# Mixed attention, convolution and pooling layer with output projection and LayerNorm

A Trainium2 kernel in Tile, and a series of changes to it. Each change is traced through the code, then its result is given.

Each large product is done by a seven-product block scheme, and `mm3` multiplies operands split into a high and a low F32R part on the TensorEngine. The first pass loads and mixes four weight blocks for each of 28 pairs in `w1` tiles and stores partial results in DRAM. The second pass streams the remaining weights through `next_w`. Every third `tick()` pops one slot of the `side` queue, whose steps run attention, convolution, pooling and the gates beside the matmuls. `out_product` and a last loop over `ys4` then form the output projection, to which the residual and LayerNorm are applied; recorded tile accesses and the slot counts of each tag order the work.

## The inputs

The reference program's inputs, by name, type and shape:

~~~text
x: float32 [1, 1024, 2048]
w_in: float32 [1, 2048, 7176]
b_f: float32 [1, 8]
conv_w: float32 [1, 3, 512]
pool_w: float32 [1, 4, 128, 128]
pool_scale: float32 [1, 512]
w_out: float32 [1, 2048, 2048]
ln_g: float32 [1, 2048]
ln_b: float32 [1, 2048]
~~~

## The kernel

This version passes the check below.

~~~python
from collections import deque
from contextlib import ExitStack
import concourse.bass as bass
import concourse.tile as tile
from concourse import mybir
from concourse._compat import with_exitstack
from concourse.masks import make_identity
F32 = mybir.dt.float32
F32R = mybir.dt.float32r
AF = mybir.ActivationFunctionType
ALU = mybir.AluOpType
AX = mybir.AxisListType
P = 128
D = 2048
S = 1024
KT = D // P
NH = 8
NST = S // P
H = S // 2
WINDOWS = (2, 4, 8, 16)
LN_EPS = 1e-5
ALPHA = 2.0 ** 0.25
SCALE = 128.0 ** -0.5
MASKED = -3.0e38
KH = KT // 2
N_PAIRS = 28
WARM_UP = 8
EARLY = 8
ALWAYS = {"xa": (4, 8), "xb": (4, 8), "xc": (4, 8), "wr": (2, 4), "wh": (4, 3)}
FIRST = {"xd": (4, 8), "c": (4, 4), "w1": (4, 9), "h1": (4, 4)}
ROWS = {"pc": (4, 7), "qk": (4, 4)}
SECOND = {"v": (4, 3), "t": (2, 11), "m": (2, 5), "pt": (4, 3)}
THIRD = {"ys": (4, 5), "gb": (4, 4), "st": (2, 6)}
def pair_roles():
    conv = [[("conv", g), ("gate", g)] for g in range(4)]
    pool = [("pool", g) for g in range(4)]
    between = conv + [pool[:2], pool[2:3], pool[3:], []]
    return [role for h in range(NH) for role in [("vg", h), ("qk", h)] + between[h]]
@with_exitstack
def layer(ctx: ExitStack, tc: tile.TileContext, xt, x, wp, wf, b_f, conv_w, pool_w, pool_scale,
          w_out, ln_g, ln_b, out):
    nc = tc.nc
    const = ctx.enter_context(tc.tile_pool(name="const", bufs=1))
    ps = ctx.enter_context(tc.tile_pool(name="ps", bufs=1, space=bass.MemoryType.PSUM))
    dr = ctx.enter_context(tc.tile_pool(name="dr", bufs=1, space=bass.MemoryType.DRAM))
    n_names = [0]
    def nm(s):
        n_names[0] += 1
        return f"{s}_{n_names[0]}"
    pools, bufs, open_pools = {}, {}, []
    def enter(name, tags):
        pool = tc.tile_pool(name=name, bufs=1, reuse_waits="tile")
        open_pools.append(pool)
        entered = pool.__enter__()
        for tag, (_, n) in tags.items():
            pools[tag], bufs[tag] = entered, n
        return entered
    def leave():
        open_pools.pop().__exit__(None, None, None)
    def tile_of(shape, dtype, name, tag):
        return pools[tag].tile(shape, dtype, tag=tag, bufs=bufs[tag], name=nm(name))
    def f4(name, tag):
        return tile_of([P, S], F32, name, tag)
    def hl(name, tag):
        return tile_of([P, 2, H], F32R, name, tag)
    def half(name, tag):
        return tile_of([P, H], F32, name, tag)
    enter("always", ALWAYS)
    enter("first", FIRST)
    def bank(tag):
        return ps.tile([P, 512], F32, tag=tag, bufs=4, name=nm(tag))
    def split(hi, lo, src):
        nc.scalar.copy(hi, src)
        nc.vector.tensor_tensor(lo, src, hi.bitcast(F32), ALU.subtract)
    def split_tile(t, src):
        split(t[:, 0], t[:, 1], src)
    def mm3(acc, wh, wl, xh, xl, start, stop, **more):
        nc.tensor.matmul(acc, wh, xh, start=start, stop=False, **more)
        nc.tensor.matmul(acc, wh, xl, start=False, stop=False, **more)
        nc.tensor.matmul(acc, wl, xh, start=False, stop=stop, **more)
    ident = const.tile([P, P], F32, tag="ident", name="ident")
    make_identity(nc, ident)
    mask = const.tile([P, P], F32, tag="mask", name="mask")
    nc.gpsimd.memset(mask, 0.0)
    nc.gpsimd.affine_select(out=mask, in_=mask, compare_op=ALU.is_ge, fill=MASKED, base=0,
                            pattern=[[1, P]], channel_multiplier=-1)
    inv_count = const.tile([P, 16], F32, tag="invc", name="inv_count")
    for i in range(16):
        nc.gpsimd.memset(inv_count[:, i : i + 1], 1.0 / (i + 1))
    warm = bank("aux")
    zeros = half("zeros", "wr")[:, :P]
    nc.vector.memset(zeros, 0.0)
    with tc.high_priority():
        for _ in range(WARM_UP):
            nc.tensor.matmul(warm[:, :P], zeros, zeros, start=True, stop=True)
    bf_sb = const.tile([P, NH], F32, tag="bf", name="bf_sb")
    cw_sb = const.tile([P, 4, 3], F32, tag="cw", name="cw_sb")
    psc_sb = const.tile([P, 4], F32, tag="psc", name="psc_sb")
    y_dram = dr.tile([KT, 2, P, H], F32, tag="yd", name="y_dram")
    a_dram = dr.tile([N_PAIRS, P, S], F32, tag="ad", name="a_dram")
    b_dram = dr.tile([N_PAIRS, P, S], F32, tag="bd", name="b_dram")
    t_dram = dr.tile([N_PAIRS, P, S], F32, tag="td", name="t_dram")
    s2_dram = dr.tile([KH, P, H], F32, tag="sd", name="s2_dram")
    s4_dram = dr.tile([KH, P, H], F32, tag="s4d", name="s4_dram")
    sy_dram = dr.tile([4, KH, P, H], F32, tag="syd", name="sy_dram")
    o_dram = dr.tile([2, 4, KH, P, H], F32, tag="od", name="o_dram")
    m_dram = dr.tile([NH * 4, H], F32, tag="md", name="m_dram")
    side = deque()
    ticks = [0]
    def at(slot, step):
        while len(side) <= slot:
            side.append([])
        side[slot].append(step)
    def tick():
        ticks[0] += 1
        if ticks[0] % 3 == 0 and side:
            for step in side.popleft():
                step()
    stream = deque()
    ready = deque()
    plan = deque()
    def fill():
        while plan and len(stream) < 2:
            raw = half("wr", "wr")
            nc.sync.dma_start(raw, plan.popleft())
            stream.append(raw)
    def next_w():
        fill()
        while stream and len(ready) < 2:
            t = hl("wh", "wh")
            split_tile(t, stream.popleft())
            ready.append((t[:, 0], t[:, 1]))
            fill()
        return ready.popleft()
    xs = {}
    def take(name, k, tag):
        xs[name, k] = hl("x" + name, tag)
        return xs[name, k]
    def load_early(k):
        r01, r23 = f4("xrow", "c"), f4("xrow", "c")
        raw, r3, r1, r2 = r01[:, :H], r01[:, H:], r23[:, :H], r23[:, H:]
        w, wh = f4("we", "w1"), tile_of([P, S], F32R, "weh", "h1")
        wl = tile_of([P, S], F32R, "wel", "h1")
        cuts = [0, 128, 512] if k == 0 else [0, 512]
        for c0, c1 in zip(cuts, cuts[1:]):
            nc.sync.dma_start(raw[:, c0:c1], xt[k, :, c0:c1])
        per = 2 if k == 0 else EARLY
        w3, wp3 = w.rearrange("p (a c) -> p a c", a=EARLY), wp[:EARLY, 0, :, k * P : k * P + P]
        for a in range(0, EARLY, per):
            nc.sync.dma_start(w3[:, a : a + per], wp3[a : a + per].rearrange("a p c -> p a c"))
        t11 = take("11", k, "xa")
        split_tile(t11, raw)
        for a in range(0, EARLY, per):
            cs = slice(a * P, (a + per) * P)
            split(wh[:, cs], wl[:, cs], w[:, cs])
        nc.sync.dma_start(r1, xt[k, :, H:])
        nc.sync.dma_start(r2, xt[KH + k, :, H:])
        nc.vector.tensor_tensor(r3, raw, r1, ALU.subtract)
        nc.gpsimd.tensor_tensor(r1, r1, r2, ALU.add)
        nc.gpsimd.tensor_tensor(r2, r1, raw, ALU.subtract)
        nc.sync.dma_start(s2_dram[k], r2)
        later = [(take("s3", k, "xd"), r3), (take("s1", k, "xc"), r1), (take("s2", k, "xb"), r2)]
        return wh, wl, later
    class Pair:
        def __init__(self, p):
            self.p = p
            self.raw = {}
            self.ca = None
        def load(self, *blocks):
            for i in blocks:
                t = f4("wb", "w1")
                with tc.high_priority():
                    nc.sync.dma_start(t, wp[self.p, i])
                self.raw[i] = t
        def mix(self):
            r = self.raw
            self.t3 = f4("t3", "w1")
            nc.gpsimd.tensor_tensor(self.t3, r[3], r[1], ALU.subtract)
            nc.gpsimd.tensor_tensor(r[1], r[1], r[0], ALU.subtract)
            nc.gpsimd.tensor_tensor(r[3], r[3], r[1], ALU.subtract)
        def mix_last(self):
            r = self.raw
            nc.gpsimd.tensor_tensor(r[2], r[2], r[3], ALU.subtract)
        def store_mixed(self):
            nc.sync.dma_start(t_dram[self.p], self.raw[2])
        def early(self, acc):
            if self.p < 2:
                self.ca = f4("ca", "c")
                nc.scalar.copy(self.ca[:, :H], acc)
            else:
                t = half("early", "wh")
                nc.scalar.copy(t, acc)
                nc.sync.dma_start(a_dram[self.p, :, :H], t)
        def products(self):
            def start():
                self.ca = f4("ca", "c")
                if self.p < EARLY:
                    nc.sync.dma_start(self.ca[:, :H], a_dram[self.p, :, :H])
            def p6():
                if self.ca is None:
                    start()
                self.b = bank("aux")
                return self.b
            def after_p6():
                self.u2 = half("u2", "wh")
                nc.vector.tensor_tensor(self.u2, self.b, self.ca[:, :H], ALU.add)
            def p5():
                self.c = bank("acc")
                return self.c
            def after_p5():
                self.cb = f4("cb", "c")
                nc.vector.tensor_tensor(self.cb[:, :H], self.c, self.u2, ALU.add)
            def after_p7():
                nc.vector.tensor_tensor(self.ca[:, H:], self.b, self.ca[:, :H], ALU.add)
                nc.vector.tensor_tensor(self.cb[:, H:], self.c, self.ca[:, H:], ALU.add)
                nc.sync.dma_start(a_dram[self.p], self.ca)
                nc.sync.dma_start(b_dram[self.p], self.cb)
            yield self, lambda: self.raw[3], "s2", p6, after_p6
            yield self, lambda: self.raw[1], "s1", p5, after_p5
            yield self, lambda: self.t3, "s3", lambda: self.b, after_p7
        def first_product(self):
            def p1():
                self.a = bank("acc")
                return self.a
            def after_p1():
                self.ca = f4("ca", "c")
                nc.scalar.copy(self.ca[:, :H], self.a)
            return self, lambda: self.raw[0], "11", p1, after_p1
    def operand(src):
        t = [tile_of([P, S], F32R, "wop", "h1") for _ in range(2)]
        split(t[0], t[1], src)
        return t
    def multiply(parts, name, acc):
        wh, wl = parts
        more = name == "s3"
        for k in range(KH):
            ws, xk = slice(k * P, k * P + P), xs[name, k]
            mm3(acc, wh[:, ws], wl[:, ws], xk[:, 0], xk[:, 1], not more and k == 0, k == KH - 1,
                skip_group_check=more)
    fw = const.tile([P, KT, 2, NH], F32R, tag="fw", name="fw")
    fgt = const.tile([P, NST, 2 * NH], F32, tag="fgt", name="fgt")
    def gate_sums(name, k0):
        acc = bank("aux")[: 2 * NH]
        for k in range(KH):
            w = fw[:, k0 + k].rearrange("p a b -> p (a b)")
            x = xs[name, k]
            nc.tensor.matmul(acc, w, x[:, 0], start=k == 0, stop=False)
            nc.tensor.matmul(acc, w, x[:, 1], start=False, stop=k == KH - 1)
        flat = half("gs", "wh")[: 2 * NH]
        nc.scalar.copy(flat, acc)
        return flat
    def turned_sums(flat):
        turned = bank("aux")[:, : 8 * NH].rearrange("p (a b) -> p a b", a=4)
        for st in range(4):
            nc.tensor.transpose(turned[:, st], flat[:, st * P : st * P + P], ident[: 2 * NH, : 2 * NH])
        return turned
    def make_s4(k):
        r, r2 = half("x12", "wr"), half("s2", "wr")
        nc.sync.dma_start(r, xt[KH + k, :, :H])
        nc.sync.dma_start(r2, s2_dram[k])
        nc.gpsimd.tensor_tensor(r, r, r2, ALU.subtract)
        nc.sync.dma_start(s4_dram[k], r)
    class OutBlocks:
        def __init__(self, i, k):
            self.i, self.k = i, k
        def load(self):
            i, k = self.i, self.k
            self.t = [half("wo", tag) for tag in ("wr", "wr", "wr", "wh")]
            for t, e, c in zip(self.t, (KH + k, KH + k, k, k), (0, 1, 0, 1)):
                nc.sync.dma_start(t, w_out[e, :, i * S + c * H : i * S + c * H + H])
        def mix(self):
            b11, b12, b21, b22 = self.t
            t3 = half("wo", "wh")
            nc.gpsimd.tensor_tensor(t3, b22, b12, ALU.subtract)
            nc.gpsimd.tensor_tensor(b12, b12, b11, ALU.subtract)
            nc.gpsimd.tensor_tensor(b22, b22, b12, ALU.subtract)
            nc.gpsimd.tensor_tensor(b21, b21, b22, ALU.subtract)
            self.t = b12, b22, t3, b21
        def store(self):
            for j, t in enumerate(self.t):
                nc.sync.dma_start(o_dram[self.i, j, self.k], t)
    pairs = [Pair(p) for p in range(N_PAIRS)]
    banks = [bank("acc") for _ in range(4)] + [bank("aux") for _ in range(4)]
    for k in range(KH):
        wh, wl, split_later = load_early(k)
        for a in range(EARLY):
            ws, x11 = slice(a * P, a * P + P), xs["11", k]
            mm3(banks[a], wh[:, ws], wl[:, ws], x11[:, 0], x11[:, 1], k == 0, k == KH - 1)
        for t, r in split_later:
            split_tile(t, r)
    for a in range(EARLY):
        pairs[a].early(banks[a])
    fraw = half("fraw", "wr")[:, : KT * NH].rearrange("p (a b) -> p a b", b=NH)
    nc.sync.dma_start(fraw, wf)
    split(fw[:, :, 0], fw[:, :, 1], fraw)
    nc.sync.dma_start(bf_sb, b_f.partition_broadcast(P))
    nc.sync.dma_start(cw_sb, conv_w)
    nc.sync.dma_start(psc_sb, pool_scale)
    def replace(name, tag, src):
        for k in range(KH):
            t = take(name, k, tag)
            r = half("xr", "wr")
            nc.sync.dma_start(r, src[k])
            split_tile(t, r)
    LATER = (("12", 2), ("22", None), ("s4", 3))
    def plan_product(p, j):
        i = LATER[j][1]
        src = t_dram[p] if i is None else wp[p, i]
        for c in range(2):
            plan.append(src[:, c * H : c * H + H])
    groups = [(0, 1)] + [(p,) for p in range(2, N_PAIRS - 2)] + [(N_PAIRS - 2, N_PAIRS - 1)]
    for group in groups:
        for j in range(3):
            for p in group:
                plan_product(p, j)
    def in_order():
        for p in pairs[:-2]:
            if p.p >= EARLY:
                yield p.first_product()
            yield from p.products()
        for p in pairs[-2:]:
            yield p.first_product()
        yield from (step for both in zip(*(p.products() for p in pairs[-2:])) for step in both)
    first_name = lambda p: "11" if p >= EARLY else "s2"
    def beside(p, name):
        if name == first_name(p) and p + 1 < N_PAIRS:
            pairs[p + 1].mix()
            pairs[p + 1].mix_last()
        if name == "s2" and p < N_PAIRS - 2:
            pairs[p].store_mixed()
            if p - 1 in outs:
                outs[p - 1].store()
            if p in outs:
                outs[p].load()
        if name == "s1" and p in outs:
            outs[p].mix()
        if name == "s3":
            if p + 2 < N_PAIRS:
                pairs[p + 2].load(0, 1, 3, 2)
            if 5 <= p < 9:
                make_s4(2 * p - 10)
                make_s4(2 * p - 9)
        if (p, name) == (N_PAIRS - 1, "11"):
            replace("12", "xa", xt[KH:, :, :H])
        if (p, name) == (N_PAIRS - 1, "s2"):
            for q in pairs[-2:]:
                q.store_mixed()
            replace("22", "xb", xt[KH:, :, H:])
        if (p, name) == (N_PAIRS - 1, "s1"):
            replace("s4", "xc", s4_dram)
    outs = {9 + n: OutBlocks(n % 2, n // 2) for n in range(2 * KH)}
    def first_pass():
        ahead = in_order()
        pairs[0].load(0, 1, 3, 2)
        pairs[0].mix()
        pairs[0].mix_last()
        pairs[1].load(0, 1, 3, 2)
        step = next(ahead)
        parts, sums = operand(step[1]()), None
        while step:
            after_it = next(ahead, None)
            parts_after = operand(after_it[1]()) if after_it else None
            p, _, name, bank_of, follow = step
            multiply(parts, name, bank_of())
            follow()
            if (p.p, name) in ((3, "s2"), (4, "s2")):
                sums = gate_sums(("11", "s3")[p.p - 3], 0)
            if (p.p, name) == (3, "s1"):
                nc.vector.tensor_copy(fgt[:, :4], turned_sums(sums))
            if (p.p, name) == (4, "s1"):
                nc.vector.tensor_tensor(fgt[:, 4:], fgt[:, :4], turned_sums(sums), ALU.subtract)
            beside(p.p, name)
            step, parts = after_it, parts_after
    first_pass()
    leave()
    enter("rows", ROWS)
    small = enter("second", SECOND)
    def gate_logits(n):
        env = {}
        def sums():
            env["flat"] = gate_sums(("12", "22")[n], KH)
        def turn():
            ns = slice(n * 4, n * 4 + 4)
            nc.vector.tensor_tensor(fgt[:, ns], turned_sums(env["flat"]), fgt[:, ns], ALU.add)
        return sums, turn
    gate_tmp = half("gatetmp", "t")
    fgz, az, lf, before, t2, poly = (
        gate_tmp[:, i * NST * NH : (i + 1) * NST * NH].rearrange("p (a b) -> p a b", b=NH) for i in range(6))
    sums_of = half("sumsof", "t")
    tri, ones = sums_of[:, :P], sums_of[:, P : 2 * P]
    nc.vector.memset(ones, 1.0)
    nc.gpsimd.memset(tri, 1.0)
    nc.gpsimd.affine_select(out=tri, in_=tri, compare_op=ALU.is_ge, fill=0.0, base=0,
                            pattern=[[1, P]], channel_multiplier=-1)
    def gate_bias():
        nc.vector.tensor_tensor(fgz, fgt[:, :, :NH], fgt[:, :, NH:], ALU.add)
        for st in range(NST):
            nc.gpsimd.tensor_tensor(fgz[:, st], fgz[:, st], bf_sb, ALU.add)
    def log_gates():
        nc.scalar.activation(az, fgz, AF.Abs)
        nc.scalar.activation(az, az, AF.Exp, scale=-1.0)
        nc.vector.tensor_scalar(t2, az, 2.0, None, ALU.add)
        nc.vector.reciprocal(t2, t2)
        nc.vector.tensor_tensor(az, az, t2, ALU.mult)
        nc.vector.tensor_tensor(t2, az, az, ALU.mult)
        nc.vector.tensor_scalar(poly, t2, 1.0 / 17, None, ALU.mult)
        for k in (15, 13, 11, 9, 7, 5, 3):
            nc.vector.scalar_tensor_tensor(poly, poly, 1.0 / k, t2, ALU.add, ALU.mult)
        nc.vector.scalar_tensor_tensor(poly, poly, 1.0, az, ALU.add, ALU.mult)
        nc.vector.tensor_scalar(lf, fgz, 0.0, None, ALU.min)
        nc.vector.scalar_tensor_tensor(lf, poly, -2.0, lf, ALU.mult, ALU.add)
        nc.vector.memset(before[:, 0], 0.0)
        for st in range(1, NST):
            nc.vector.tensor_tensor(before[:, st], before[:, st - 1], lf[:, st - 1], ALU.add)
    ncum = const.tile([P, NH, NST], F32, tag="ncum", name="ncum")
    def sum_gates():
        acc = bank("aux")[:, : NST * NH]
        nc.tensor.matmul(acc, tri, lf.rearrange("p a b -> p (a b)"), start=True, stop=False)
        nc.tensor.matmul(acc, ones, before.rearrange("p a b -> p (a b)"), start=False, stop=True)
        nc.vector.tensor_scalar(ncum, acc.rearrange("p (a b) -> p b a", b=NH), -1.0, None, ALU.mult)
    for n, slot in ((0, 3), (1, 7)):
        sums, turn = gate_logits(n)
        at(slot, sums)
        at(slot + 2, turn)
    for slot, step in ((10, gate_bias), (11, log_gates), (15, sum_gates)):
        at(slot, step)
    arrived = {}
    def load_pair(p):
        ca, cb = f4("pa", "pc"), f4("pb", "pc")
        nc.sync.dma_start(ca, a_dram[p])
        nc.sync.dma_start(cb, b_dram[p])
        arrived[p] = ca, cb
    def second(p, j):
        acc, name = bank("acc"), LATER[j][0]
        for c in range(2):
            wh, wl = next_w()
            for i in range(4):
                k = c * 4 + i
                ws = slice(i * P, i * P + P)
                x = xs[name, k]
                mm3(acc, wh[:, ws], wl[:, ws], x[:, 0], x[:, 1], k == 0, k == KH - 1)
                tick()
        ca, cb = arrived[p]
        dst = (ca[:, :H], ca[:, H:], cb[:, :H])[j]
        at(0, lambda: nc.vector.tensor_tensor(dst, acc, dst, ALU.add))
    def silu(g):
        nc.scalar.activation(g, g, AF.Silu)
        return g
    def store_y(e, y, n):
        nc.sync.dma_start(y_dram[e, n], y[:, n * H : n * H + H])
    def attention(h, q, kk, vt, gate):
        qs, ks, t, pt, v, o, top, down, total = {}, {}, {}, {}, {}, {}, {}, {}, {}
        def split_to(dst, key, src, n, scale=None):
            def go():
                th, part = hl("qk", "qk"), src[:, n * H : n * H + H]
                if scale is None:
                    split(th[:, 0], th[:, 1], part)
                else:
                    nc.scalar.activation(th[:, 0], part, AF.Copy, scale=scale)
                    nc.vector.scalar_tensor_tensor(th[:, 1], part, scale, th[:, 0].bitcast(F32), ALU.mult, ALU.subtract)
                dst[key] = th
            return go
        def turn_v(n):
            def go():
                acc, th = bank("aux"), hl("v", "v")
                for a in range(4):
                    c = (n * 4 + a) * P
                    nc.tensor.transpose(acc[:, a * P : a * P + P], vt[:, c : c + P], ident)
                split(th[:, 0], th[:, 1], acc)
                v[n] = th
            return go
        def first(n, j):
            return max(0, j - 4 * n) * P
        def scores(n, j):
            def go():
                tj, c0 = half("t", "t"), first(n, j)
                t[n, j] = tj
                cw = min(c0, 256)
                if cw < c0:
                    nc.gpsimd.memset(tj[:, cw:c0], 0.0)
                acc = bank("aux")
                js = slice(j % 4 * P, j % 4 * P + P)
                kj = ks[j // 4]
                mm3(acc[:, cw:], kj[:, 0, js], kj[:, 1, js], qs[n][:, 0, cw:], qs[n][:, 1, cw:], True, True)
                ck = ncum[:, h, j : j + 1]
                plain = c0
                if j >= 4 * n:
                    plain = c0 + P
                    nc.vector.scalar_tensor_tensor(tj[:, c0:plain], acc[:, c0:plain], ck, mask, ALU.add, ALU.add)
                if plain < H:
                    nc.scalar.activation(tj[:, plain:H], acc[:, plain:], AF.Identity, bias=ck)
            return go
        def fold(kept, n, j, op, eng):
            c0 = first(n, j)
            if j == 1:
                kept[n] = half("m", "m")
                if c0:
                    eng.tensor_copy(kept[n][:, :c0], t[n, 0][:, :c0])
            prev = t[n, 0] if j == 1 else kept[n]
            eng.tensor_tensor(kept[n][:, c0:], prev[:, c0:], t[n, j][:, c0:], op)
        def fold_max(n, j):
            return lambda: fold(top, n, j, ALU.max, nc.vector)
        def across(m, op):
            turned = half("mt", "m")
            part = small.tile([P, 16], F32, tag="part", bufs=2, name=nm("part"))
            quads = small.tile([32, 4, 16], F32, tag="quads", bufs=2, name=nm("quads"))
            w = small.tile([32, 32], F32, tag="w32", bufs=2, name=nm("w32"))
            nc.gpsimd.memset(w, 0.0)
            nc.vector.transpose(turned, m)
            nc.vector.tensor_reduce(part, turned.rearrange("p (b k) -> p b k", k=32), AX.X, op)
            for a in range(4):
                nc.vector.tensor_copy(quads[:, a], part[a * 32 : a * 32 + 32])
            nc.vector.tensor_reduce(w[:, :16], quads.rearrange("p a b -> p b a"), AX.X, op, negate=op == ALU.max)
            return w
        def to_all(w, r):
            turned = small.tile([32, 32], F32, tag="w32t", bufs=2, name=nm("w32t"))
            nc.vector.transpose(turned, w)
            nc.sync.dma_start(m_dram[r].rearrange("(b p) -> b p", p=32), turned[:16])
            spread = half("mb", "m")
            nc.sync.dma_start(spread, m_dram[r].partition_broadcast(P))
            return spread
        def find_top(n):
            def go():
                down[n] = to_all(across(top[n], ALU.max), h * 4 + n)
            return go
        def shift(n, j):
            def go():
                tj, c0 = t[n, j], first(n, j)
                nc.gpsimd.tensor_tensor(tj[:, c0:], tj[:, c0:], down[n][:, c0:], ALU.add)
            return go
        def probs(n, j):
            def go():
                tj, c0 = t[n, j], first(n, j)
                nc.scalar.activation(tj[:, c0:], tj[:, c0:], AF.Exp)
                if j:
                    fold(total, n, j, ALU.add, nc.gpsimd)
            return go
        def parts(n, j):
            def go():
                cw, th = min(first(n, j), 256), hl("pt", "pt")
                split(th[:, 0, cw:], th[:, 1, cw:], t[n, j][:, cw:])
                pt[n, j] = th
            return go
        def values(n, j):
            def go():
                if j == 0:
                    o[n] = bank("aux")
                cw = min(first(n, j), 256)
                js = slice(j % 4 * P, j % 4 * P + P)
                vj, th = v[j // 4], pt.pop((n, j))
                mm3(o[n][:, cw:], vj[:, 0, js], vj[:, 1, js], th[:, 0, cw:], th[:, 1, cw:], j == 0, j == 4 * n + 3)
            return go
        def invert(n):
            def go():
                w = across(total[n], ALU.add)
                nc.vector.reciprocal(w[:, :16], w[:, :16])
                total[n] = to_all(w, h * 4 + 2 + n)
            return go
        def finish(n):
            def go():
                y = gate[:, n * H : n * H + H]
                nc.vector.tensor_tensor(y, o[n], y, ALU.mult)
                nc.vector.tensor_tensor(y, y, total[n], ALU.mult)
                store_y(h, gate, n)
                if n:
                    at(1, sums_of_y(h, gate))
            return go
        for n in range(2):
            at(n, split_to(qs, n, q, n, SCALE))
            at(n, split_to(ks, n, kk, n))
        for n, s0, e0 in ((0, 3, 11), (1, 7, 19)):
            js = 4 * n + 4
            for j in range(js):
                at(s0 + j, scores(n, j))
                if j:
                    at(s0 + j, fold_max(n, j))
                at(e0 + j, shift(n, j))
                at(e0 + j + 1, probs(n, j))
            for j in range(js):
                at(e0 + j + 2, parts(n, j))
                at(e0 + j + 3, values(n, j))
            at(s0 + js, find_top(n))
            at((4, 9)[n], turn_v(n))
            at(e0 + js + 2, invert(n))
            at(e0 + js + 7, finish(n))
    def pool_steps(g, u, gate):
        w = WINDOWS[g]
        env = {}
        def means():
            src, d, i = u, 1, 0
            sums = [f4("sum", "qk"), f4("sum", "qk")]
            while d < w:
                dst = sums[i % 2]
                nc.gpsimd.tensor_copy(dst[:, :d], src[:, :d])
                nc.gpsimd.tensor_tensor(dst[:, d:], src[:, d:], src[:, : S - d], ALU.add)
                src, d, i = dst, 2 * d, i + 1
            env["z"] = sums[i % 2]
            nc.gpsimd.tensor_tensor(src[:, : w - 1], src[:, : w - 1], inv_count[:, : w - 1], ALU.mult)
            nc.gpsimd.tensor_scalar(src[:, w - 1 :], src[:, w - 1 :], 1.0 / w, None, ALU.mult)
            nc.gpsimd.tensor_tensor(env["z"], src, u, ALU.subtract)
            pw = small.tile([P, P], F32, tag="pw", bufs=1, name=nm("pw"))
            nc.sync.dma_start(pw, pool_w[g])
            env["pw"] = pw
        def split_pw():
            pwh = small.tile([P, 2, P], F32R, tag="pwh", bufs=1, name=nm("pwh"))
            split(pwh[:, 0], pwh[:, 1], env["pw"])
            env["pw"] = pwh
        def split_z(n):
            def go():
                z = hl("z", "pt")
                split(z[:, 0], z[:, 1], env["z"][:, n * H : n * H + H])
                env["z", n] = z
            return go
        def mix(n):
            def go():
                ns = slice(n * H, n * H + H)
                acc, pwh, z = bank("aux"), env["pw"], env["z", n]
                mm3(acc, pwh[:, 0], pwh[:, 1], z[:, 0], z[:, 1], True, True)
                nc.vector.scalar_tensor_tensor(gate[:, ns], acc, psc_sb[:, g : g + 1], gate[:, ns],
                                               ALU.mult, ALU.mult)
                store_y(12 + g, gate, n)
                if n:
                    at(1, difference(4 + g, gate))
            return go
        for slot, step in ((7, means), (9, split_pw), (13, split_z(0)), (14, split_z(1)), (16, mix(0)), (17, mix(1))):
            at(slot, step)
    def difference(k, y):
        def go():
            s3 = half("s3y", "m")
            nc.gpsimd.tensor_tensor(s3, y[:, :H], y[:, H:], ALU.subtract)
            nc.sync.dma_start(sy_dram[2, k], s3)
        return go
    def sums_of_y(k, y):
        def go():
            a21, s3 = half("a21", "m"), half("s3y", "m")
            nc.sync.dma_start(a21, y_dram[KH + k, 1])
            nc.sync.dma_start(s3, sy_dram[2, k])
            nc.gpsimd.tensor_tensor(s3, y[:, H:], s3, ALU.subtract)
            nc.sync.dma_start(sy_dram[1, k], s3)
            nc.gpsimd.tensor_tensor(a21, y[:, H:], a21, ALU.add)
            nc.sync.dma_start(sy_dram[0, k], a21)
            nc.gpsimd.tensor_tensor(y[:, :H], y[:, :H], s3, ALU.subtract)
            nc.sync.dma_start(sy_dram[3, k], y[:, :H])
        return go
    def conv_steps(g, cc, cb):
        u = cb
        nc.gpsimd.tensor_tensor(u, u, cc, ALU.mult)
        y = cc
        def taps():
            nc.vector.tensor_scalar(y, u, cw_sb[:, g, 2:3], None, ALU.mult)
            nc.vector.scalar_tensor_tensor(y[:, 1:], u[:, : S - 1], cw_sb[:, g, 1:2], y[:, 1:], ALU.mult, ALU.add)
        def last_tap():
            nc.vector.scalar_tensor_tensor(y[:, 2:], u[:, : S - 2], cw_sb[:, g, 0:1], y[:, 2:], ALU.mult, ALU.add)
        at(2, taps)
        at(3, last_tap)
        return y
    def conv_gate(g, y, gate, b):
        nc.gpsimd.tensor_tensor(y, y, silu(gate), ALU.mult)
        def last():
            nc.vector.tensor_tensor(y, y, b, ALU.mult)
            for n in range(2):
                store_y(8 + g, y, n)
            at(1, difference(g, y))
        at(3, last)
    held = {}
    def use(role, g, a, b):
        if role == "vg":
            held[g] = a, silu(b)
        elif role == "qk":
            attention(g, a, b, *held.pop(g))
        elif role == "pool":
            pool_steps(g, b, silu(a))
        elif role == "conv":
            held["conv"] = conv_steps(g, a, b)
        else:
            conv_gate(g, held.pop("conv"), a, b)
    BLOCKS = {
        "y11": ("xa", lambda k: y_dram[KH + k, 0]),
        "ys3": ("xb", lambda k: sy_dram[2, k]),
        "ys2": (lambda k: "pc" if k < 4 else "qk", lambda k: sy_dram[1, k]),
        "ys1": (lambda k: "pc" if k < 3 else "ys", lambda k: sy_dram[0, k]),
        "y22": ("xb", lambda k: y_dram[k, 1]),
        "y12": (lambda k: "pc" if k < 4 else "qk", lambda k: y_dram[k, 0]),
        "ys4": (lambda k: "pc" if k < 3 else "ys", lambda k: sy_dram[3, k]),
    }
    def fetch(name, k, slot):
        tag, src = BLOCKS[name]
        raw = []
        def load():
            raw.append(half("yr", "wr"))
            nc.sync.dma_start(raw[0], src(k))
        at(slot, load)
        at(slot + 2, lambda: split_tile(take(name, k, tag if isinstance(tag, str) else tag(k)), raw[0]))
    def b_block(i, j, h, k):
        return w_out[k + KH * (1 - h), :, i * S + j * H : i * S + j * H + H]
    WEIGHTS = {
        "y11": lambda i, k: b_block(i, 0, 0, k), "ys3": lambda i, k: o_dram[i, 2, k],
        "ys2": lambda i, k: o_dram[i, 1, k], "ys1": lambda i, k: o_dram[i, 0, k],
        "y22": lambda i, k: o_dram[i, 3, k], "y12": lambda i, k: b_block(i, 0, 1, k),
        "ys4": lambda i, k: b_block(i, 1, 1, k),
    }
    for name in WEIGHTS:
        for i in range(2):
            if (name, i) != ("ys4", 1):
                plan.extend(WEIGHTS[name](i, k) for k in range(KH))
    roles = pair_roles()
    load_pair(0)
    load_pair(1)
    for group in groups:
        for j in range(3):
            for p in group:
                second(p, j)
            if j == 0:
                for p in range(group[-1] + 1, min(group[-1] + 2 + (group[-1] == N_PAIRS - 3), N_PAIRS)):
                    load_pair(p)
                if group == groups[-1]:
                    for k in range(KH):
                        fetch("y11", k, k if k < KH - 1 else 16)
            if j == 1 and group == groups[-1]:
                for k in range(KH):
                    fetch("ys3", k, k + 4 if k < KH - 1 else 20)
        for p in group:
            at(1, lambda p=p: use(*roles[p], *arrived.pop(p)))
    part = {}
    def view(name, i, st, tag=None):
        if (name, i, st // 2) not in part:
            part[name, i, st // 2] = f4(name, tag)
        return part[name, i, st // 2][:, st % 2 * H : st % 2 * H + H]
    bst = {}
    def stats_of(s, r):
        if s not in bst:
            bst[s] = (small.tile([P, 5, 6], F32, tag="bst", bufs=8, name=nm("bst")), [])
        n = len(bst[s][1])
        bst[s][1].append(n)
        nc.vector.bn_stats(bst[s][0][:, n], r)
    PLACE = {"c11": (0, 0), "c12": (0, 1), "c21": (4, 0), "c22": (4, 1)}
    def residual_at(slot, name, i, st):
        env, (s0, c) = {}, PLACE[name]
        s, c = s0 + st, 2 * i + c
        def load():
            env["x"] = half("xr", "st")
            nc.sync.dma_start(env["x"], x[s * P : s * P + P, c * H : c * H + H])
        def work():
            r = view(name, i, st)
            nc.vector.scalar_tensor_tensor(r, env["x"], ALPHA, r, ALU.mult, ALU.add)
            if name == "c22":
                stats_of(s, r)
        at(slot, load)
        at(slot + 3, work)
    def evac(name, i, st, acc):
        if name == "y11":
            nc.scalar.copy(view("c11", i, st, "xc"), acc)
        elif name == "ys3":
            nc.scalar.copy(view("c21", i, st, "xc"), acc)
        elif name == "ys2":
            u2, u3 = view("c12", i, st, "xa"), view("c21", i, st)
            nc.vector.tensor_tensor(u2, acc, view("c11", i, st), ALU.add)
            nc.gpsimd.tensor_tensor(u3, u3, u2, ALU.add)
        elif name == "ys1":
            c12 = view("c12", i, st)
            nc.vector.tensor_tensor(view("c22", i, st, "xa"), acc, view("c21", i, st), ALU.add)
            nc.vector.tensor_tensor(c12, acc, c12, ALU.add)
        else:
            name = {"y22": "c21", "y12": "c11", "ys4": "c12"}[name]
            r = view(name, i, st)
            nc.vector.tensor_tensor(r, acc, r, ALU.add)
            stats_of(PLACE[name][0] + st, r)
    def out_product(name, i, tag):
        banks = [bank(tag) for _ in range(4)]
        for k in range(KH):
            wh, wl = next_w()
            yt = xs[name, k]
            for st in range(4):
                sl = slice(st * P, st * P + P)
                mm3(banks[st], yt[:, 0, sl], yt[:, 1, sl], wh, wl, k == 0, k == KH - 1)
                if k == KH - 1:
                    evac(name, i, st, banks[st])
                tick()
    eps = const.tile([P, 1], F32, tag="eps", name="eps")
    nc.gpsimd.memset(eps, LN_EPS)
    gb = []
    def load_gb():
        for src in (ln_g, ln_b):
            for hh in range(2):
                t = f4("gb", "gb")
                nc.sync.dma_start(t, src[hh * S : hh * S + S].partition_broadcast(P))
                gb.append(t)
    def norm_steps(s, tail=False):
        env = {}
        def stats():
            n = len(bst[s][1])
            mv = small.tile([P, 4], F32, tag="stat", bufs=6, name=nm("mv"))
            nc.vector.bn_aggr(mv[:, 0:2], bst[s][0][:, :n].rearrange("p a b -> p (a b)"))
            nc.scalar.activation(mv[:, 2:3], mv[:, 1:2], AF.Sqrt, bias=eps)
            nc.vector.reciprocal(mv[:, 2:3], mv[:, 2:3])
            nt = small.tile([P, 4], F32, tag="stat", bufs=6, name=nm("nt"))
            nc.vector.tensor_scalar(nt[:, 0:1], mv[:, 1:2], LN_EPS, -0.5, ALU.add, ALU.mult)
            nc.vector.tensor_scalar(nt[:, 1:2], mv[:, 2:3], mv[:, 2:3], nt[:, 0:1], ALU.mult, ALU.mult)
            nc.vector.tensor_scalar(nt[:, 2:3], nt[:, 1:2], 1.5, mv[:, 2:3], ALU.add, ALU.mult)
            if tail:
                nc.vector.tensor_scalar(nt[:, 3:4], mv[:, 0:1], nt[:, 2:3], -1.0, ALU.mult, ALU.mult)
            env["mv"], env["nt"] = mv, nt
        def piece(c):
            def go():
                mv, nt = env["mv"], env["nt"]
                cs = slice(c % 2 * H, c % 2 * H + H)
                r = view(("c11", "c12", "c21", "c22")[s // 4 * 2 + c % 2], c // 2, s % 4)
                g, b = gb[c // 2][:, cs], gb[2 + c // 2][:, cs]
                if tail and c in ((1, 2) if s < 3 else (2,)):
                    nc.scalar.activation(r, r, AF.Identity, bias=nt[:, 3:4], scale=nt[:, 2:3])
                    nc.gpsimd.tensor_tensor(r, r, g, ALU.mult)
                    nc.gpsimd.tensor_tensor(r, r, b, ALU.add)
                else:
                    nc.vector.scalar_tensor_tensor(r, r, mv[:, 0:1], g, ALU.subtract, ALU.mult)
                    nc.vector.scalar_tensor_tensor(r, r, nt[:, 2:3], b, ALU.mult, ALU.add)
                nc.sync.dma_start(out[s * P : s * P + P, c * H : c * H + H], r)
            return go
        return [stats] + [piece(c) for c in ((2, 1, 0, 3) if tail else range(4))]
    last = {}
    def keep_w(k, slot):
        def load():
            last[k] = half("wl", "wr")
            nc.sync.dma_start(last[k], WEIGHTS["ys4"](1, k))
        def parts():
            t = hl("wlast", "xb")
            split_tile(t, last[k])
            last[k] = t
        at(slot, load)
        at(slot + 2, parts)
    def after(name, i):
        nonlocal small
        if name == "ys3" and i == 0:
            for k in range(KH - 1):
                fetch("ys2", k, (0, 1, 2, 3, 4, 5, 7)[k])
        if name == "ys3" and i == 1:
            leave()
            small = enter("third", THIRD)
            fetch("ys2", KH - 1, 0)
            for k in range(KH):
                fetch("ys1", k, 2 + 2 * k)
        if name == "ys2":
            for st in range(4):
                residual_at(2 + 2 * st, "c11", i, st)
            for k in range(4 * i, 4 * i + 4):
                fetch("y22", k, 4 + 2 * (k - 4 * i))
        if name == "ys1":
            for n, c in enumerate(("c22", "c21", "c12")):
                for st in range(4):
                    residual_at(1 + 4 * n + st + (n > 0) * 2 * i, c, i, st)
            for k in range(4 * i, 4 * i + 4):
                fetch("y12", k, 2 + 2 * (k - 4 * i))
        if name == "y22":
            for k in range(4 * i, 4 * i + 4):
                fetch("ys4", k, 1 + 2 * (k - 4 * i))
            if i == 0:
                at(9, load_gb)
            else:
                for st in range(4):
                    for n, step in enumerate(norm_steps(4 + st)):
                        at(1 + 5 * st + n, step)
                for k in range(KH):
                    keep_w(k, 3 + 3 * k)
    for n, name in enumerate(WEIGHTS):
        for i in range(2):
            if (name, i) != ("ys4", 1):
                out_product(name, i, "acc" if n < 2 or i else "aux")
                after(name, i)
    for st in range(4):
        cuts = [0, H] if st < 3 else [0, H // 2, H]
        sl = slice(st * P, st * P + P)
        for c0, c1 in zip(cuts, cuts[1:]):
            acc = bank("acc")
            for k in range(KH):
                yt, w = xs["ys4", k], last[k]
                mm3(acc[:, c0:c1], yt[:, 0, sl], yt[:, 1, sl], w[:, 0, c0:c1], w[:, 1, c0:c1], k == 0, k == KH - 1)
                tick()
            r = view("c12", 1, st)[:, c0:c1]
            nc.vector.tensor_tensor(r, acc[:, c0:c1], r, ALU.add)
            stats_of(st, r)
        while side:
            for step in side.popleft():
                step()
        for step in norm_steps(st, True):
            step()
    while open_pools:
        leave()
def kernel(**inputs):
    import numpy as np
    import concourse.bacc as bacc
    from concourse.bass_utils import run_bass_kernel_spmd
    a = {n: np.asarray(v) for n, v in inputs.items()}
    x = a["x"].reshape(S, D)
    w_in = a["w_in"].reshape(D, -1)
    seg = np.cumsum([0, 1024, 1024, 1024, 1024, 8, 512, 512, 512, 512, 512, 512])
    q0, k0, v0, g0, f0, cb0, cc0, ch0, gc0, pu0, gp0, _ = (int(i) for i in seg)
    bases = {"vg": (v0, g0), "qk": (q0, k0), "pool": (gp0, pu0), "conv": (cc0, ch0), "gate": (gc0, cb0)}
    starts = [tuple(base + g * P for base in bases[role]) for role, g in pair_roles()]
    wb = w_in.reshape(2, KH, P, -1)
    wp = np.stack([[wb[i, :, :, s : s + P] for i in range(2) for s in pair] for pair in starts])
    wp = wp.transpose(0, 1, 3, 2, 4).reshape(N_PAIRS, 4, P, S)
    wf = w_in[:, f0 : f0 + NH].reshape(KT, P, NH).transpose(1, 0, 2)
    ins = {
        "xt": x.T.reshape(KT, P, S),
        "x": x,
        "wp": wp,
        "wf": wf,
        "b_f": a["b_f"].reshape(NH),
        "conv_w": a["conv_w"].reshape(3, 4, P).transpose(2, 1, 0),
        "pool_w": a["pool_w"].reshape(4, P, P),
        "pool_scale": a["pool_scale"].reshape(4, P).T,
        "w_out": a["w_out"].reshape(KT, P, D),
        "ln_g": a["ln_g"].reshape(D),
        "ln_b": a["ln_b"].reshape(D),
    }
    nc = bacc.Bacc("TRN2", target_bir_lowering=False, num_devices=1, dynamic_dma_scratch_size=2048)
    arrays, args = {}, []
    for name, v in ins.items():
        arrays[name] = np.ascontiguousarray(v)
        args.append(nc.dram_tensor(name, arrays[name].shape, F32, kind="ExternalInput").ap())
    args.append(nc.dram_tensor("out", (S, D), F32, kind="ExternalOutput").ap())
    with tile.TileContext(nc, schedule_with_timeline_sim=True) as tc:
        layer(tc, *args)
    r = run_bass_kernel_spmd(nc, [arrays], core_ids=[0])
    return r.results[0]["out"].reshape(1, S, D)
~~~

## The check

Each version is built for the chip and then run in the instruction-level simulator with its race detector on. The run must end, and the outputs must be finite and agree with the reference within bounds. A version can fail by a data race (a PSUM bank conflict among them), a semaphore race, a deadlock, NaN or inf, wrong values, a read of memory that it has not written, or a refusal by the build. The simulator fills memory that was never written with NaN and refuses most reads of bytes that still belong to an earlier tile. Tile gives a tile its slot at its first write; tiles of one tag take their slots in the order in which the code first writes them, while other ready work may be reordered; a deadlock over slots is found when the kernel is built.

## Change 1, to the kernel above

~~~diff
--- before.py
+++ after.py
@@ -169,8 +169,7 @@
         def load(self, *blocks):
             for i in blocks:
                 t = f4("wb", "w1")
-                with tc.high_priority():
-                    nc.sync.dma_start(t, wp[self.p, i])
+                nc.sync.dma_start(t, wp[self.p, i])
                 self.raw[i] = t
         def mix(self):
             r = self.raw
@@ -323,38 +322,44 @@
         yield from (step for both in zip(*(p.products() for p in pairs[-2:])) for step in both)
     first_name = lambda p: "11" if p >= EARLY else "s2"
     def beside(p, name):
-        if name == first_name(p) and p + 1 < N_PAIRS:
-            pairs[p + 1].mix()
-            pairs[p + 1].mix_last()
-        if name == "s2" and p < N_PAIRS - 2:
+        if p >= N_PAIRS - 2:
+            if (p, name) == (N_PAIRS - 1, "11"):
+                for q in pairs[-2:]:
+                    q.store_mixed()
+                replace("12", "xa", xt[KH:, :, :H])
+            if (p, name) == (N_PAIRS - 1, "s2"):
+                replace("22", "xb", xt[KH:, :, H:])
+            if (p, name) == (N_PAIRS - 1, "s1"):
+                replace("s4", "xc", s4_dram)
+            return
+        if name == first_name(p):
             pairs[p].store_mixed()
             if p - 1 in outs:
                 outs[p - 1].store()
+        if name == "s2":
+            pairs[p + 1].load(0, 1, 3, 2)
             if p in outs:
                 outs[p].load()
-        if name == "s1" and p in outs:
-            outs[p].mix()
+        if name == "s1":
+            pairs[p + 1].mix()
+            pairs[p + 1].mix_last()
+            if p == N_PAIRS - 3:
+                pairs[-1].load(0, 1, 3, 2)
         if name == "s3":
-            if p + 2 < N_PAIRS:
-                pairs[p + 2].load(0, 1, 3, 2)
+            if p == N_PAIRS - 3:
+                pairs[-1].mix()
+                pairs[-1].mix_last()
+            if p in outs:
+                outs[p].mix()
             if 5 <= p < 9:
                 make_s4(2 * p - 10)
                 make_s4(2 * p - 9)
-        if (p, name) == (N_PAIRS - 1, "11"):
-            replace("12", "xa", xt[KH:, :, :H])
-        if (p, name) == (N_PAIRS - 1, "s2"):
-            for q in pairs[-2:]:
-                q.store_mixed()
-            replace("22", "xb", xt[KH:, :, H:])
-        if (p, name) == (N_PAIRS - 1, "s1"):
-            replace("s4", "xc", s4_dram)
     outs = {9 + n: OutBlocks(n % 2, n // 2) for n in range(2 * KH)}
     def first_pass():
         ahead = in_order()
         pairs[0].load(0, 1, 3, 2)
         pairs[0].mix()
         pairs[0].mix_last()
-        pairs[1].load(0, 1, 3, 2)
         step = next(ahead)
         parts, sums = operand(step[1]()), None
         while step:
~~~

The change drops the high priority on weight-block loads, issues the load and mix of pairs 1 to 26 later and those of pair 27 earlier in beside, and moves the store_mixed calls of pairs 8 to 27 and the store and mix calls of OutBlocks to other products. Two things are to be checked: whether the nine w1 slots suffice around p == N_PAIRS - 3, where pairs[-1] is loaded and mixed, and whether each mix precedes the operand call that reads its raw blocks or t3.

A pair uses five `w1` tiles: four blocks and `t3`. `pairs[26].load` stands after the s2 product of pair 25. By then `operand` has read `raw[0]`, `raw[3]` and `raw[1]` of pair 25 and `store_mixed` has read `raw[2]`, so only its `t3` is still unread, and that is split before s1 is multiplied. After s1 come `pairs[26].mix()` and `pairs[-1].load(0, 1, 3, 2)`: five tiles plus four, nine. `pairs[-1].mix()` wants a tenth, but it stands after s3, and that trip has already called `operand(after_it[1]())` on `raw[0]` of pair 26, its last reader. Four tiles plus five make nine.

Each trip splits the next product's block before multiplying. In the s3 trip of pair p this is `raw[3]` of p + 1, or `raw[0]` from `EARLY` on; the mix of p + 1 came one trip earlier, after s1. Pair 27 is mixed after s3 of pair 25, and its `raw[3]` is first split during s2 of pair 26. Its `raw[0]` is never altered by a mix. Every mix precedes its `operand` call.

Verdict: it passes the check.

Result: the version passed the check.

## Change 2, to the kernel above

~~~diff
--- before.py
+++ after.py
@@ -718,7 +718,7 @@
                         fetch("y11", k, k if k < KH - 1 else 16)
             if j == 1 and group == groups[-1]:
                 for k in range(KH):
-                    fetch("ys3", k, k + 4 if k < KH - 1 else 20)
+                    fetch("ys3", k, k + 4)
         for p in group:
             at(1, lambda p=p: use(*roles[p], *arrived.pop(p)))
     part = {}
~~~

The change schedules the last ys3 fetch, for k = 7, at slot 11 instead of slot 20, in line with the other seven. Two things are to be checked: whether difference(7, gate) writes sy_dram[2, 7] before that fetch's load reads it, and whether the four wr slots can serve this load beside the y11 load for k = 7 and the tiles in stream.

The only writer of `sy_dram[2, 7]` is `difference(7, gate)`, which belongs to pool 3, pair 25. Each `second` makes 8 ticks and every third tick pops one slot. Group `(25,)` ends at tick 48 + 24 × 24 = 624, so its `use` at slot 1 runs at 630. `mix(1)` at slot 17 runs at 684 and queues `difference` at slot 1, which is tick 690. The `ys3` fetches are queued at tick 656, after four more calls of `second`, and slot 0 is then 657. Slot 11 is 690 as well. A slot's steps run in the order of their appending: the load was appended at 656, `difference` at 684. The load of k = 7 is therefore traced first and reads a block that nothing has written.

At tick 690 the raw tiles for `y11` and `ys3` and the two in `stream` outnumber the four `wr` slots. Each is released by a `split_tile` that needs no waiting tile, so loads are only delayed. The unwritten block of `sy_dram` goes into `xs["ys3", 7]`.

Verdict: it produces NaN or inf.

Result: the version produced NaN or inf.

~~~text
NonfiniteError: sy_dram_116 has 65536 nan elements, 100%
~~~

## Change 3, on top of change 1

~~~diff
--- before.py
+++ after.py
@@ -169,7 +169,8 @@
         def load(self, *blocks):
             for i in blocks:
                 t = f4("wb", "w1")
-                nc.sync.dma_start(t, wp[self.p, i])
+                with tc.high_priority():
+                    nc.sync.dma_start(t, wp[self.p, i])
                 self.raw[i] = t
         def mix(self):
             r = self.raw
@@ -332,34 +333,41 @@
             if (p, name) == (N_PAIRS - 1, "s1"):
                 replace("s4", "xc", s4_dram)
             return
+        following = pairs[p + 1 : p + 2 + (p == N_PAIRS - 3)]
         if name == first_name(p):
             pairs[p].store_mixed()
             if p - 1 in outs:
                 outs[p - 1].store()
         if name == "s2":
-            pairs[p + 1].load(0, 1, 3, 2)
+            for q in following:
+                q.load(0, 1, 3, 2)
             if p in outs:
                 outs[p].load()
         if name == "s1":
-            pairs[p + 1].mix()
-            pairs[p + 1].mix_last()
-            if p == N_PAIRS - 3:
-                pairs[-1].load(0, 1, 3, 2)
+            for q in following:
+                q.mix()
+                q.mix_last()
         if name == "s3":
-            if p == N_PAIRS - 3:
-                pairs[-1].mix()
-                pairs[-1].mix_last()
             if p in outs:
                 outs[p].mix()
             if 5 <= p < 9:
                 make_s4(2 * p - 10)
                 make_s4(2 * p - 9)
+        if (p, name) == (N_PAIRS - 1, "11"):
+            replace("12", "xa", xt[KH:, :, :H])
+        if (p, name) == (N_PAIRS - 1, "s2"):
+            for q in pairs[-2:]:
+                q.store_mixed()
+            replace("22", "xb", xt[KH:, :, H:])
+        if (p, name) == (N_PAIRS - 1, "s1"):
+            replace("s4", "xc", s4_dram)
     outs = {9 + n: OutBlocks(n % 2, n // 2) for n in range(2 * KH)}
     def first_pass():
         ahead = in_order()
         pairs[0].load(0, 1, 3, 2)
         pairs[0].mix()
         pairs[0].mix_last()
+        pairs[1].load(0, 1, 3, 2)
         step = next(ahead)
         parts, sums = operand(step[1]()), None
         while step:
~~~

The change restores high-priority block loads and the initial pairs[1].load, loads and mixes the last two pairs together at p == N_PAIRS - 3, and adds replace calls after the return in beside. Two things are to be checked: whether pairs[1], loaded twice, frees the w1 tiles of its first load, and whether nine w1 slots let both t3 tiles of the last two pairs be written.

`pairs[1].load(0, 1, 3, 2)` runs before the loop, and `beside(0, "s2")` runs it again through `following`. Each call makes new `wb` tiles and replaces `self.raw[i]`. The first four have a single accessor, their DMA, so they are released when it completes, and the mix reads the second four. Five tiles of pair 0 plus the first four make nine.

After s2 of pair 25, `following` is pairs 26 and 27: eight blocks beside `t3` of pair 25, nine. The s1 trip splits that `t3`, and `t3` of pair 26 takes its slot. `t3` of pair 27 is a tenth tile. `raw[0]` of pair 26 is read by its own mix, which has its tile, and by `operand` for product "11". That split stands later in the code, but it reads only `raw[0]` and writes two `h1` tiles, whose slots the s1 product of pair 25 frees. It is ready work, so it runs and releases `raw[0]` for the tenth tile. The calls added after `return` see only p below 26 and never fire.

Verdict: it passes the check.

Result: the version passed the check.

## Change 4, to the kernel above

~~~diff
--- before.py
+++ after.py
@@ -30,7 +30,7 @@
 FIRST = {"xd": (4, 8), "c": (4, 4), "w1": (4, 9), "h1": (4, 4)}
 ROWS = {"pc": (4, 7), "qk": (4, 4)}
 SECOND = {"v": (4, 3), "t": (2, 11), "m": (2, 5), "pt": (4, 3)}
-THIRD = {"ys": (4, 5), "gb": (4, 4), "st": (2, 6)}
+THIRD = {"ys": (4, 5), "gb": (4, 4), "st": (2, 6), "wx": (4, 2)}
 def pair_roles():
     conv = [[("conv", g), ("gate", g)] for g in range(4)]
     pool = [("pool", g) for g in range(4)]
@@ -119,6 +119,7 @@
     stream = deque()
     ready = deque()
     plan = deque()
+    ahead, n_split = [2], [0]
     def fill():
         while plan and len(stream) < 2:
             raw = half("wr", "wr")
@@ -126,8 +127,9 @@
             stream.append(raw)
     def next_w():
         fill()
-        while stream and len(ready) < 2:
-            t = hl("wh", "wh")
+        while stream and len(ready) < ahead[0]:
+            n_split[0] += 1
+            t = hl("wh", "wx" if n_split[0] % 5 < ahead[0] - 2 else "wh")
             split_tile(t, stream.popleft())
             ready.append((t[:, 0], t[:, 1]))
             fill()
@@ -734,47 +736,71 @@
         bst[s][1].append(n)
         nc.vector.bn_stats(bst[s][0][:, n], r)
     PLACE = {"c11": (0, 0), "c12": (0, 1), "c21": (4, 0), "c22": (4, 1)}
-    def residual_at(slot, name, i, st):
-        env, (s0, c) = {}, PLACE[name]
-        s, c = s0 + st, 2 * i + c
+    def load_x(name, i, st):
+        s, c = PLACE[name][0] + st, 2 * i + PLACE[name][1]
+        xr = half("xr", "st")
+        nc.sync.dma_start(xr, x[s * P : s * P + P, c * H : c * H + H])
+        return xr
+    def residual_at(slot, i, st):
+        env = {}
         def load():
-            env["x"] = half("xr", "st")
-            nc.sync.dma_start(env["x"], x[s * P : s * P + P, c * H : c * H + H])
+            env["x"] = load_x("c22", i, st)
         def work():
-            r = view(name, i, st)
+            r = view("c22", i, st)
             nc.vector.scalar_tensor_tensor(r, env["x"], ALPHA, r, ALU.mult, ALU.add)
-            if name == "c22":
-                stats_of(s, r)
+            stats_of(4 + st, r)
         at(slot, load)
         at(slot + 3, work)
-    def evac(name, i, st, acc):
+    GOES_TO = {"y22": "c21", "y12": "c11", "ys4": "c12"}
+    banks_set, last_x = {}, [None]
+    def preset_at(slot, name, i, st, tag):
+        env = {}
+        def load():
+            env["x"] = load_x(GOES_TO[name], i, st)
+        def work():
+            acc = banks_set[name, i, st] = bank(tag)
+            if name == "ys2":
+                nc.scalar.copy(acc, view("c11", i, st))
+            else:
+                nc.scalar.activation(acc, env["x"], AF.Copy, scale=ALPHA)
+                last_x[0] = env["x"]
+        if name != "ys2":
+            at(slot, load)
+        at(slot + 3, work)
+    def evac(name, i, st, acc, preset):
         if name == "y11":
             nc.scalar.copy(view("c11", i, st, "xc"), acc)
         elif name == "ys3":
             nc.scalar.copy(view("c21", i, st, "xc"), acc)
         elif name == "ys2":
             u2, u3 = view("c12", i, st, "xa"), view("c21", i, st)
-            nc.vector.tensor_tensor(u2, acc, view("c11", i, st), ALU.add)
-            nc.gpsimd.tensor_tensor(u3, u3, u2, ALU.add)
+            if preset:
+                nc.scalar.copy(u2, acc)
+                nc.vector.tensor_tensor(u3, acc, u3, ALU.add)
+            else:
+                nc.vector.tensor_tensor(u2, acc, view("c11", i, st), ALU.add)
+                nc.gpsimd.tensor_tensor(u3, u3, u2, ALU.add)
         elif name == "ys1":
             c12 = view("c12", i, st)
             nc.vector.tensor_tensor(view("c22", i, st, "xa"), acc, view("c21", i, st), ALU.add)
             nc.vector.tensor_tensor(c12, acc, c12, ALU.add)
         else:
-            name = {"y22": "c21", "y12": "c11", "ys4": "c12"}[name]
+            name = GOES_TO[name]
             r = view(name, i, st)
             nc.vector.tensor_tensor(r, acc, r, ALU.add)
             stats_of(PLACE[name][0] + st, r)
     def out_product(name, i, tag):
-        banks = [bank(tag) for _ in range(4)]
+        preset = (name, i, 0) in banks_set
+        banks = [banks_set.pop((name, i, st)) if preset else bank(tag) for st in range(4)]
         for k in range(KH):
             wh, wl = next_w()
             yt = xs[name, k]
             for st in range(4):
                 sl = slice(st * P, st * P + P)
-                mm3(banks[st], yt[:, 0, sl], yt[:, 1, sl], wh, wl, k == 0, k == KH - 1)
+                mm3(banks[st], yt[:, 0, sl], yt[:, 1, sl], wh, wl, k == 0 and not preset, k == KH - 1,
+                    skip_group_check=preset)
                 if k == KH - 1:
-                    evac(name, i, st, banks[st])
+                    evac(name, i, st, banks[st], preset)
                 tick()
     eps = const.tile([P, 1], F32, tag="eps", name="eps")
     nc.gpsimd.memset(eps, LN_EPS)
@@ -835,18 +861,16 @@
         if name == "ys3" and i == 1:
             leave()
             small = enter("third", THIRD)
+            ahead[0] = 4
             fetch("ys2", KH - 1, 0)
             for k in range(KH):
                 fetch("ys1", k, 2 + 2 * k)
         if name == "ys2":
-            for st in range(4):
-                residual_at(2 + 2 * st, "c11", i, st)
             for k in range(4 * i, 4 * i + 4):
                 fetch("y22", k, 4 + 2 * (k - 4 * i))
         if name == "ys1":
-            for n, c in enumerate(("c22", "c21", "c12")):
-                for st in range(4):
-                    residual_at(1 + 4 * n + st + (n > 0) * 2 * i, c, i, st)
+            for st in range(4):
+                residual_at(1 + st, i, st)
             for k in range(4 * i, 4 * i + 4):
                 fetch("y12", k, 2 + 2 * (k - 4 * i))
         if name == "y22":
~~~

The change lets next_w split further ahead using a new wx tag, defines preset_at to seed PSUM banks for out_product, and limits residual_at to c22. Two things are to be checked: whether the wh and wx slots cover the tiles in ready plus those being multiplied, and whether c11, c12 and c21 each receive ALPHA times x exactly once before stats_of reads them.

`next_w` fills `ready` up to `ahead[0]` tiles and pops one. While `ahead[0]` is 2, `n_split[0] % 5 < 0` never holds: two tiles in `ready` and one being multiplied use the three `wh` slots. With `ahead[0] = 4`, four in `ready` and one being multiplied are five consecutive splits; residues 0 and 1 go to the two `wx` slots, the other three to `wh`. At the switch a split can wait only for matmuls on tiles already split, so the slots suffice.

`after` now calls `residual_at(1 + st, i, st)`, and its `work` adds `ALPHA` times x to `view("c22", i, st)` alone. For the other three the scaled x stands only in `preset_at`, whose name appears nowhere but in its `def`. `banks_set` therefore stays empty and `preset` is false for every product. c11, c12 and c21 collect matmul sums only, zero times x, and `stats_of` and the normalisation take them so. Rows 0 to 511 lack the residual in every column, among them c12 with i = 1, columns 1536 to 2047; rows 512 to 1023 lack it in c21.

Verdict: it gives wrong values.

Result: the version gave wrong values.

~~~text
output 0 (1, 1024, 2048): relative error 8.342e-01 (under 2e-2 is asked for); farthest at (0, 0, 1777): -4.1716108322143555 for 1.2715119123458862
~~~

## Change 5, on top of change 3

~~~diff
--- before.py
+++ after.py
@@ -27,7 +27,7 @@
 WARM_UP = 8
 EARLY = 8
 ALWAYS = {"xa": (4, 8), "xb": (4, 8), "xc": (4, 8), "wr": (2, 4), "wh": (4, 3)}
-FIRST = {"xd": (4, 8), "c": (4, 4), "w1": (4, 9), "h1": (4, 4)}
+FIRST = {"xd": (4, 8), "c": (4, 4), "w1": (4, 8), "h1": (4, 4)}
 ROWS = {"pc": (4, 7), "qk": (4, 4)}
 SECOND = {"v": (4, 3), "t": (2, 11), "m": (2, 5), "pt": (4, 3)}
 THIRD = {"ys": (4, 5), "gb": (4, 4), "st": (2, 6)}
@@ -169,8 +169,7 @@
         def load(self, *blocks):
             for i in blocks:
                 t = f4("wb", "w1")
-                with tc.high_priority():
-                    nc.sync.dma_start(t, wp[self.p, i])
+                nc.sync.dma_start(t, wp[self.p, i])
                 self.raw[i] = t
         def mix(self):
             r = self.raw
@@ -367,7 +366,6 @@
         pairs[0].load(0, 1, 3, 2)
         pairs[0].mix()
         pairs[0].mix_last()
-        pairs[1].load(0, 1, 3, 2)
         step = next(ahead)
         parts, sums = operand(step[1]()), None
         while step:
@@ -731,7 +729,7 @@
                         fetch("y11", k, k if k < KH - 1 else 16)
             if j == 1 and group == groups[-1]:
                 for k in range(KH):
-                    fetch("ys3", k, k + 4 if k < KH - 1 else 20)
+                    fetch("ys3", k, k + 4)
         for p in group:
             at(1, lambda p=p: use(*roles[p], *arrived.pop(p)))
     part = {}
@@ -931,7 +929,7 @@
         arrays[name] = np.ascontiguousarray(v)
         args.append(nc.dram_tensor(name, arrays[name].shape, F32, kind="ExternalInput").ap())
     args.append(nc.dram_tensor("out", (S, D), F32, kind="ExternalOutput").ap())
-    with tile.TileContext(nc, schedule_with_timeline_sim=True) as tc:
+    with tile.TileContext(nc) as tc:
         layer(tc, *args)
     r = run_bass_kernel_spmd(nc, [arrays], core_ids=[0])
     return r.results[0]["out"].reshape(1, S, D)
~~~

The change cuts w1 to eight slots, drops the high priority and the initial pairs[1].load, moves the last ys3 fetch to slot 11, and builds without schedule_with_timeline_sim. Two things are to be checked: whether sy_dram[2, 7] is written before the ys3 fetch for k = 7 reads it, and whether t3 of pairs[-2] can obtain a w1 slot once both last pairs are loaded.

The one writer of `sy_dram[2, 7]` is `difference(7, gate)` of pool 3, pair 25. Each `second` makes 8 ticks and every third tick pops a slot. The `use` of pair 25, queued at tick 624, runs at 630, its `mix(1)` at 684, `difference` at 690. The `ys3` load for k = 7 is queued at 656 for slot 11, also 690, and stands earlier in that list, so it reads before the write. Only running the kernel shows this; slots are settled when it is built.

After s2 of pair 25, `following` is pairs 26 and 27, and their loads write eight `wb` tiles. Once `t3` of pair 25 is split, they hold all eight `w1` slots. After s1, `t3` of pair 26 needs a ninth. Its writer reads `r[3]` and `r[1]`, so the in-place update of `r[1]`, which reads `r[0]`, waits for it; `r[3]` and then `mix_last` on `r[2]` wait behind. No block of pair 26 is released. `t3` of pair 27 is later in the tag, so its four blocks wait too. Eight are held and none can be freed.

Verdict: it deadlocks.

Result: the version deadlocked.

~~~text
DeadlockException: Deadlock detected!
Tile t3_670_4312 (needed by I-4313, InstTensorTensor from kernel.py::177) is waiting for a slot of tag 'w1' of pool 'first' (bufs=8); all of that tag's slots are held by wb_658_4265, wb_659_4267, wb_660_4269, wb_661_4271, wb_662_4273, wb_663_4275, wb_664_4277, wb_665_4279.
Tile x22_706_4520 (needed by I-4523, InstTensorCopy from kernel.py::73) is waiting for a slot of tag 'xb' of pool 'always' (bufs=8); all of that tag's slots are held by xs2_19_159, xs2_28_210, xs2_37_261, xs2_46_312, xs2_55_363, xs2_64_414, xs2_73_465, xs2_82_516.
Tile xr_715_4541 (needed by I-4542, InstDMACopy from kernel.py::302) is waiting for a slot of tag 'wr' of pool 'always' (bufs=4); all of that tag's slots are held by xr_707_4521, xr_709_4526, xr_711_4531, xr_713_4536.
[cut]
~~~

## Change 6, on top of change 3

~~~diff
--- before.py
+++ after.py
@@ -27,7 +27,7 @@
 WARM_UP = 8
 EARLY = 8
 ALWAYS = {"xa": (4, 8), "xb": (4, 8), "xc": (4, 8), "wr": (2, 4), "wh": (4, 3)}
-FIRST = {"xd": (4, 8), "c": (4, 4), "w1": (4, 9), "h1": (4, 4)}
+FIRST = {"xd": (4, 8), "c": (4, 4), "w1": (4, 8), "h1": (4, 4)}
 ROWS = {"pc": (4, 7), "qk": (4, 4)}
 SECOND = {"v": (4, 3), "t": (2, 11), "m": (2, 5), "pt": (4, 3)}
 THIRD = {"ys": (4, 5), "gb": (4, 4), "st": (2, 6)}
@@ -353,21 +353,12 @@
             if 5 <= p < 9:
                 make_s4(2 * p - 10)
                 make_s4(2 * p - 9)
-        if (p, name) == (N_PAIRS - 1, "11"):
-            replace("12", "xa", xt[KH:, :, :H])
-        if (p, name) == (N_PAIRS - 1, "s2"):
-            for q in pairs[-2:]:
-                q.store_mixed()
-            replace("22", "xb", xt[KH:, :, H:])
-        if (p, name) == (N_PAIRS - 1, "s1"):
-            replace("s4", "xc", s4_dram)
     outs = {9 + n: OutBlocks(n % 2, n // 2) for n in range(2 * KH)}
     def first_pass():
         ahead = in_order()
         pairs[0].load(0, 1, 3, 2)
         pairs[0].mix()
         pairs[0].mix_last()
-        pairs[1].load(0, 1, 3, 2)
         step = next(ahead)
         parts, sums = operand(step[1]()), None
         while step:
@@ -731,7 +722,7 @@
                         fetch("y11", k, k if k < KH - 1 else 16)
             if j == 1 and group == groups[-1]:
                 for k in range(KH):
-                    fetch("ys3", k, k + 4 if k < KH - 1 else 20)
+                    fetch("ys3", k, k + 4)
         for p in group:
             at(1, lambda p=p: use(*roles[p], *arrived.pop(p)))
     part = {}
@@ -931,7 +922,7 @@
         arrays[name] = np.ascontiguousarray(v)
         args.append(nc.dram_tensor(name, arrays[name].shape, F32, kind="ExternalInput").ap())
     args.append(nc.dram_tensor("out", (S, D), F32, kind="ExternalOutput").ap())
-    with tile.TileContext(nc, schedule_with_timeline_sim=True) as tc:
+    with tile.TileContext(nc) as tc:
         layer(tc, *args)
     r = run_bass_kernel_spmd(nc, [arrays], core_ids=[0])
     return r.results[0]["out"].reshape(1, S, D)
~~~

The change cuts w1 to eight slots, removes the replace calls after the return in beside and the initial pairs[1].load, moves the last ys3 fetch to slot 11, and drops schedule_with_timeline_sim. Two things are to be checked: whether eight w1 slots admit both last pairs' blocks and their t3 tiles, and whether difference writes sy_dram[2, 7] before the ys3 fetch for k = 7 loads it.

In the version it starts from, `beside` returns for p of 26 and 27, so the removed `replace` calls never ran; those above the `return` remain. After s2 of pair 25, `following` is pairs 26 and 27, and `q.load(0, 1, 3, 2)` writes eight `wb` tiles. When `t3` of pair 25 has been split, these hold all eight `w1` slots. After s1, `nc.gpsimd.tensor_tensor(self.t3, r[3], r[1], ALU.subtract)` of pair 26 needs a ninth. The update of `r[1]` from `r[0]` overwrites what that line reads and must wait; `r[3]` waits for `r[1]`, and `mix_last` on `r[2]` for `r[3]`. Pair 27's `t3` comes later under the tag, and its mix waits likewise. Each of the eight blocks has an accessor behind a `t3` without a slot: the circle is closed.

`difference(7, gate)`, from pair 25's `mix(1)` at tick 684, runs at tick 690. The `ys3` load for k = 7, queued at tick 656 for slot 11, falls on 690 too and was appended first, so it reads an unwritten block. That second fault needs a run; the deadlock already stops the build.

Verdict: it deadlocks.

Result: the version deadlocked.

~~~text
DeadlockException: Deadlock detected!
Tile t3_670_4312 (needed by I-4313, InstTensorTensor from kernel.py::178) is waiting for a slot of tag 'w1' of pool 'first' (bufs=8); all of that tag's slots are held by wb_658_4265, wb_659_4267, wb_660_4269, wb_661_4271, wb_662_4273, wb_663_4275, wb_664_4277, wb_665_4279.
Tile x22_706_4520 (needed by I-4523, InstTensorCopy from kernel.py::73) is waiting for a slot of tag 'xb' of pool 'always' (bufs=8); all of that tag's slots are held by xs2_19_159, xs2_28_210, xs2_37_261, xs2_46_312, xs2_55_363, xs2_64_414, xs2_73_465, xs2_82_516.
Tile xr_715_4541 (needed by I-4542, InstDMACopy from kernel.py::303) is waiting for a slot of tag 'wr' of pool 'always' (bufs=4); all of that tag's slots are held by xr_707_4521, xr_709_4526, xr_711_4531, xr_713_4536.
[cut]
~~~
